# A change to a kernel

A Trainium2 kernel in raw Bass. Each change is traced through the code before it is run; then its result is given, and at the end why.

## The inputs

From the reference program:

~~~python
D_MODEL = 1024
BATCH = 1
SEQ = 512
DEPTH = 2
SSM_WIDTH = D_MODEL // 2
SSM_GROUP = 16
SSM_GROUPS = SSM_WIDTH // SSM_GROUP
SSM_STATE = 64
POOL_WIDTH = D_MODEL // 2
POOL_WINDOWS = (2, 4, 8, 16)
POOL_GROUP = POOL_WIDTH // len(POOL_WINDOWS)
HEAD_DIM = 64
N_HEADS = (D_MODEL // 2) // HEAD_DIM
N_KV_HEADS = 2
GQA_GROUP = N_HEADS // N_KV_HEADS
ATTN_WIDTH = N_HEADS * HEAD_DIM
KV_WIDTH = N_KV_HEADS * HEAD_DIM
BRANCH_WIDTH = D_MODEL // 2
N_BRANCH = 3
CMP_BLOCK = 32
CMP_STRIDE = 16
CMP_HIDDEN = 256
SEL_BLOCK = 64
SEL_TOP = 16
WINDOW = 512
Q_BLOCK = 64
ROPE_THETA = 10000.0
FF_HIDDEN = -(-8 * D_MODEL // (3 * 256)) * 256
DEEPNORM_ALPHA = (2 * DEPTH) ** 0.25
DEEPNORM_BETA = (8 * DEPTH) ** -0.25
LN_EPS = 1e-5
NEG = -1e30
IN_SIZES = (SSM_WIDTH, POOL_WIDTH, ATTN_WIDTH) + (KV_WIDTH,) * 6 + (3 * N_HEADS, N_BRANCH * D_MODEL)
IN_WIDTH = sum(IN_SIZES)
IN_OFFSETS = tuple(sum(IN_SIZES[:i + 1]) for i in range(len(IN_SIZES) - 1))
~~~

The reference program's inputs, by name, type and shape:

~~~text
x: float32 [1, 512, 1024]
positions: int32 [1, 512]
w_in: float32 [2, 1024, 5400]
ssm_a_re: float32 [2, 32, 64]
ssm_a_im: float32 [2, 32, 64]
ssm_log_dt: float32 [2, 32]
ssm_b_re: float32 [2, 32, 64, 16]
ssm_b_im: float32 [2, 32, 64, 16]
ssm_c_re: float32 [2, 32, 16, 64]
ssm_c_im: float32 [2, 32, 16, 64]
ssm_d: float32 [2, 512]
ssm_w_glu: float32 [2, 512, 1024]
pool_w: float32 [2, 4, 128, 128]
pool_scale: float32 [2, 512]
cmp_pos: float32 [2, 2, 32, 64]
cmp_w1: float32 [2, 2, 2048, 256]
cmp_b1: float32 [2, 2, 256]
cmp_w2: float32 [2, 2, 256, 64]
w_branch: float32 [2, 3, 512, 1024]
w_out: float32 [2, 1024, 1024]
ln_g: float32 [2, 2, 1024]
ln_b: float32 [2, 2, 1024]
ffn_w_in: float32 [2, 1024, 5632]
ffn_w_out: float32 [2, 2816, 1024]
~~~

## The kernel

This version passes the check below. Parts that the changes do not touch are left out, as marked.

~~~python
import math
from contextlib import ExitStack
import numpy as np
import concourse.bass as bass
from concourse import mybir
D, S, L, P = 1024, 512, 2, 128
KD = D // P
FF = 2816
KF = FF // P
HD, CH, NCMP, CSTR = 64, 256, 31, 16
NP = 32
SG, SC, SN = 32, 16, 64
# ... lines 13 to 39 left out
SM = {}
# ... lines 41 to 53 left out
def build_program(nc, wstream, w1s, smalls, norms, consts, xin, pos, out):
# ... lines 55 to 62 left out
    scr_k = nc.dram_tensor("scratch_k", (4, SC, 8, 2 * P), f32).ap()
# ... lines 64 to 120 left out
    identb = own("identb", [P, P], mybir.dt.bfloat16)
    dmaskb = own("dmaskb", [P, P], mybir.dt.bfloat16)
# ... lines 123 to 196 left out
    qhis, qlos = (qhi, qhi_b, qhi, qhi_b), (qlo, qlo_b[0], qlo, qlo_b[1])
    krh = place("krh", used["sm"][0] + SM["bre"][0], [P, 2, S], f32r)
    krl = place("krl", used["kro"][0], [P, 2, S], f32r)
# ... lines 200 to 216 left out
    with ctx:
        ps = ctx.enter_context(nc.psum_tensor("ps", [P, 8, S], f32))
# ... lines 219 to 252 left out
        s_psum, s_max, s_exp, s_ratio, p_first, p_second, s_tpsum, pt_first, pt_second, o_psum, o_hi, o_ready = (
            sem(n) for n in ("s_psum", "s_max", "s_exp", "s_ratio", "p_first", "p_second", "s_tpsum", "pt_first", "pt_second", "o_psum", "o_hi", "o_ready"))
# ... lines 255 to 279 left out
        def sbank(i):
            return 4 if i % 2 == 0 else 0
        def turned_at(i, kv):
            n = P * (i % 8 // 2 + 1)
            return (2, n * kv) if n <= S // 2 else (2 + kv, 0)
# ... lines 285 to 312 left out
        def _(sp):
# ... lines 314 to 321 left out
            for half in range(2):
                for g in range(4):
# ... lines 324 to 327 left out
                    part = slice(2 * half, 2 * half + 2), slice(2 * P * g, 2 * P * g + 2 * P)
# ... lines 329 to 331 left out
        def _(pool):
# ... lines 333 to 354 left out
            def cmul(orr, oi, ar, ai, br, bi, t1, t2):
                tt(t1, ar, br, MUL)
# ... lines 357 to 361 left out
                tt(t2, ai, br, MUL)
                pool.drain()
                return tt(oi, t1, t2, ADD)
            for l in range(L):
# ... lines 366 to 384 left out
                for w in (1, 2, 4):
                    lo, n = slice(1, w + 1), slice(w + 1, 2 * w + 1)
# ... lines 387 to 397 left out
                while 2 * w < NCH:
# ... lines 399 to 401 left out
                    old, new = slice(0, w), slice(w, 2 * w)
# ... lines 403 to 423 left out
        def _(pe):
# ... lines 425 to 436 left out
            def x_quarter(n, half, g, x_before):
                cols = slice(2 * P * half, 2 * P * half + 2 * P)
# ... lines 439 to 513 left out
            for l in range(L):
# ... lines 515 to 558 left out
                def s5_kernels(b, j):
# ... lines 560 to 562 left out
                    for q in range(2):
                        for g in range(4):
                            for par in range(2):
                                rows = slice(64 * par, 64 * par + 64)
                                m = pe.matmul(ps[2 * SC * g:2 * SC * g + SC, 2 + par, 0:P], bch[rows, q, 4 * j + g, :], wmats[j % 2][rows, q, g, 0:P],
# ... lines 568 to 583 left out
                def s5_outputs(b, j):
# ... lines 585 to 589 left out
                    if j:
                        pe.wait_ge(yfm_in, b)
                    tp, wm, u = toeps[j % 2], wmats[j % 2], u8s[j]
                    def o(gp, par, h):
                        if j == 3:
                            return ps[64 * h:64 * h + 64, 3 + 4 * par, 64 * gp:64 * gp + 64]
                        return ps[64 * h:64 * h + 64, 6 + par, 64 * gp:64 * gp + 64]
                    for gp in range(4):
                        for par in range(2):
                            for h in range(2):
                                pe.matmul(o(gp, par, h), u[:, 2 * gp + par, :], tp[:, 2 * gp + par, 64 * h:64 * h + 64], start=gp == 0, stop=False)
                    for gp in range(4):
                        for q in range(2):
                            for par in range(2):
                                rows = slice(64 * par, 64 * par + 64)
                                for h in range(2):
                                    m = pe.matmul(o(gp, par, h), hst[rows, q, gp, 0:NCH], wm[rows, q, gp, SC + 64 * h:SC + 64 * h + 64], start=False,
                                                  stop=gp == 3 and q == 1)
                    m.then_inc(y_psum, 1)
                def s5_back(b, bank):
                    pe.wait_ge(y8_ready, b + 2)
                    for t in range(4):
                        m = pe.transpose(ps[:, bank, P * t:P * t + P], y8[:, t, :, :].rearrange("p g c -> p (g c)"), ident)
                    m.then_inc(yt_psum, 1)
                def b1_evicted(i):
                    return ao + OB1 + i + 3
                def b1_slab(i):
                    if i == 1:
                        pe.wait_ge(vt_ready, l * 4 + 1)
                    if b1_bank(i) == 2:
                        pe.wait_ge(ka_copied, l * 4 + i // 3)
                    x_slab(hl_ + OB1 // 2, i, b1_bank(i), act_out_freed, b1_evicted(i - 2))
                a2_slab(3)
                pe.wait_ge(qgate_tanh, l + 1)
                pe.wait_ge(hid_copied, l + 1)
                for i in range(2):
                    for j in range(2):
                        rows = slice(64 * j, 64 * j + 2 * NP)
                        m = pe.transpose(ps[:, 6 + j, 2 * NP * i:2 * NP * i + 2 * NP], hidt[rows, P * i:P * i + P], ident[rows, rows])
                m.then_inc(hid_psum, 1)
                s5_turn(l * 4, 0)
                b1_slab(0)
                pe.wait_ge(vtok_ready, l + 1)
                s5_kernels(l * 4, 0)
                b1_slab(1)
                pe.wait_ge(hid_ready, l + 1)
                w2 = smv("w2", 4, HD)
                for h in range(2):
                    for m2 in range(2):
                        pe.matmul(ps[64 * h:64 * h + 64, 6, 0:NCMP], w2[:, m2, :], hgt[:, m2, NP * h:NP * h + NCMP],
                                  start=m2 == 0, stop=m2 == 1)
                for h in range(2):
                    for m2 in range(2):
                        m = pe.matmul(ps[NP * h:NP * h + NCMP, 7, 0:HD], hgt[:, 2 + m2, NP * h:NP * h + NCMP], w2[:, 2 + m2, :],
                                      start=m2 == 0, stop=m2 == 1)
                m.then_inc(kc_psum, 1)
                s5_states(l * 4, 0)
                b1_slab(2)
                b1_slab(3)
                s5_turn(l * 4 + 1, 1)
                for j in range(3):
                    s5_outputs(l * 4 + j, j)
                    s5_states(l * 4 + j + 1, j + 1)
                    pe.wait_ge(act_out_freed, b1_evicted(3 * j + 3))
                    s5_kernels(l * 4 + j + 1, j + 1)
                    if j == 2:
                        pe.matmul(ps[:, 5, :], cnv("rot"), qraw_a[:, :], start=True, stop=True).then_inc(qrot_psum, 1)
                    b1_slab(3 * j + 4)
                    s5_back(l * 4 + j, 6)
                    if j < 2:
                        b1_slab(3 * j + 5)
                        b1_slab(3 * j + 6)
                        s5_turn(l * 4 + j + 2, j + 2)
                def compressed_scores(j, bank):
                    q = att_bufs(j)[0]
                    for t in range(4):
                        m = pe.matmul(ps[:, bank, 2 * NP * t:2 * NP * t + 2 * NP], q[:, P * t:P * t + P], kct[:, :], start=True, stop=True)
                    m.then_inc(cs_psum, 1)
                def compressed_turned(j):
                    pc = att_bufs(j)[2]
# ... lines 670 to 687 stand in the diff
                    pe.wait_ge(p_second, l * 32 + (i + 1))
                    for k in range(t + 1):
                        for kv in range(2):
                            bank, at = turned_at(i, kv)
                            m = pe.transpose(ps[:, bank, at + P * k:at + P * k + P], prob[:, i % 3, kv, P * k:P * k + P], ident)
                    m.then_inc(s_tpsum, 1)
                def weighted(i):
                    j, t, br = i // 8, i % 8 // 2, i % 2
                    if i % 8 == 0:
                        pe.wait_ge(o_ready, l * 4 + (j + 1))
                    pe.wait_ge(pt_first, l * 32 + (i + 1))
                    if t > 1:
                        pe.wait_ge(pt_second, l * 16 + (4 * j + (i % 8 - 3)))
                    for k in range(t + 1):
                        for kv in range(2):
                            pe.matmul(ps[64 * kv:64 * kv + 64, 7, P * t:P * t + P], vtok[:, br, k, 64 * kv:64 * kv + 64],
                                      probt[:, i % 2, kv, P * k:P * k + P], start=i % 8 == 0 and k == 0, stop=False)
                    if i % 8 == 3:
                        pe.wait_ge(cs_tready, l * 4 + (j + 1))
                    if br and t:
                        for t2 in range(t) if t == 1 else ():
                            pe.matmul(ps[:, 7, P * t2:P * t2 + P], vct[:, :], pct[:, P * t2:P * t2 + P], start=False, stop=False)
                        m = pe.matmul(ps[:, 7, P * t:P * t + P], vct[:, :], pct[:, P * t:P * t + P], start=False, stop=i % 8 == 7)
                    if i % 8 == 7:
                        m.then_inc(o_psum, 1)
                def part_slab(n, k0, k1):
                    if k0 == 0:
                        pe.wait_ge(lo_ready, l * NSLAB + (n + 3))
                        pe.wait_ge(act_out_freed, ao + (n + 2))
                    m = products(6, n % 2, [(k, k) for k in range(k0, k1)], xh, xl, k0 == 0, k1 == KD)
                    if k1 == KD:
                        m.then_inc(slab_done, 1)
                pe.wait_ge(ka_copied, l * 4 + 4)
                pe.wait_ge(masks_ready, 2)
                pe.wait_ge(q_ready, l * 4 + 2)
                compressed_scores(0, 3)
                scores(0)
                pe.wait_ge(act_out_freed, b1_evicted(10))
                pe.wait_ge(x_state_taken, l * 4 + 4)
                scores(1)
                pe.wait_ge(yfm_in, l * 4 + 3)
                part_slab(OB1 + 11, 0, KD)
                def mix(g):
                    if g == 0:
                        pe.wait_ge(pool_ready, l + 1)
                    if g > 1:
                        pe.wait_ge(mix_ready, l * 4 + g)
                    pe.matmul(ps[:, mix_bank(g), :], smv("wpool", 4, P)[:, g, :], pla[:, g, :], start=True, stop=True).then_inc(mix_psum, 1)
                for i in range(32):
                    j, u = i // 8, i % 8
                    turned(i)
                    if u == 0 and j:
# ... lines 740 to 747 stand in the diff
                        pe.wait_ge(cs_taken, l * 4 + 1)
                        s5_outputs(l * 4 + 3, 3)
                    if i == 1:
                        s5_back(l * 4 + 3, 3)
                    if j < 3 or u < 6:
                        at, k0, k1 = unit_part(j, u)
                        part_slab(first_slab(j) + at, k0, k1)
                    else:
                        mix(2 * u - 12)
                        mix(2 * u - 11)
                    if i == 2:
                        pe.wait_ge(yfm_in, l * 4 + 4)
                    if u == 2:
                        compressed_turned(j)
                    if i == 0:
                        pe.wait_ge(y8_ready, l * 4 + 5)
                    weighted(i)
                four = [(k, k) for k in range(4)]
                four_up = [(4 + k, k) for k in range(4)]
                with pe.Fori(0, NGL // 2) as i:
                    h = hl_ + OGL // 2 + i
                    pe.wait_ge(ys_ready, l * 4 + 4)
                    pe.wait_ge(act_out_freed, ao + ACT_OUTS + 2)
                    for c in range(2):
                        pe.wait_ge(lo_ready, h * 2 + (c + 3))
                        pe.wait_ge(dve_out_freed, do + DGL + i * 4 + (2 * c + 2))
                        products(2 * c, c, four, ysh, ysl)
                        products(2 * c + 1, c, four_up, ysh, ysl).then_inc(slab_done, 1)
                pe.wait_ge(mix_ready, l * 4 + 5)
                pe.wait_ge(dve_out_freed, do + DC + 2)
                for c in range(2 * NC):
                    q, pr = c % 5, c // 5
                    first = do + DC + 8 * pr
                    bank = (0, 2, 0, 1, 2)[q]
                    if q in (2, 3):
                        x_slab(hl_ + OC // 2, c, bank, dve_out_freed, first + (4 + (q - 2) + 1))
                        continue
                    pe.wait_ge(lo_ready, l * NSLAB + OC + c + 3)
                    if q == 0:
                        pe.wait_ge(mg_tanh, l * 4 + pr + 1)
                    else:
                        pe.wait_ge(dve_out_freed, first + {1: 4, 4: 8}[q])
                    if c == 1:
                        pe.wait_ge(glu_ready, l * 4 + 4)
                    hi, lo = {0: (plh, pll), 1: (glh, gll), 4: (nsh, nsl)}[q]
                    products(bank, c % 2, four, hi, lo)
                    products(bank + 1, c % 2, four_up, hi, lo).then_inc(slab_done, 1)
                to_tokens(l * 2, l * NSLAB + OO, KD // 2, mgh, mgl, do + 4 + DF, mg_ready, lambda s: l * 4 + s + 1, xt)
                first_pair(l * 2 + 1, l * NSLAB + OF, xt)
                for c in (2, 3):
                    x_slab(hl_ + OF // 2, c, c, dve_out_freed, do + DF + (c + 1))
                with pe.Fori(0, NF // 4 - 1) as i:
                    for c in range(4):
                        h = hl_ + OF // 2 + 2 + i * 2
                        x_slab(h, c, c, dve_out_freed, do + DF + 4 + i * 4 + (c + 1))
                to_tokens(l * 2 + 1, l * NSLAB + OG, KF // 2, hh, hl, do + 4 + DVE_OUTS, ff_ready, lambda s: l * KF + 2 * s + 2, xt)
            turn_back(2 * L - 1, 1, xt)
        @block.scalar
        def _(act):
            def split_hi(h, c):
                act.wait_ge(raw_loaded[c % 2], (h + (c // 2 + 1)) * 16)
                act.wait_ge(slab_done, h * 2 + (c + 1))
                act.activation(whi[:, c % 2, :], raw[:, c % 2, :], ACT.Copy).then_inc(hi_ready, 1)
            def slab_out(h, c):
                act.wait_ge(slab_done, h * 2 + (c + 3))
            def deviations(n, half):
                pair = slice(2 * half, 2 * half + 2)
                act.wait_ge(ln_var, n * 2 + half + 1)
                act.activation(lnrs[:, pair], lnrs[:, pair], ACT.Sqrt).then_inc(ln_sd, 1)
            def normalized(n, half, rt):
                act.wait_ge(ln_scalars, n * 2 + half + 1)
                for t in (2 * half, 2 * half + 1):
                    for fh in (0, 1) if half and n < 2 * L - 1 else (1,):
                        x = act.activation(rt[:, t, S * fh:S * fh + S], ps[:, tile_bank(fh, t), :], ACT.Identity,
                                           bias=lnnb[:, t:t + 1], scale=lnrs[:, t:t + 1])
                    x.then_inc(ln_second, 1)
            def gained(n, half, g, rt, last):
                if last and g % 2:
                    return
                act.wait_ge(xt_psum, n * 8 + 4 * half + g + 1)
# ... lines 828 to 851 left out
            for q in range(4):
                part = slice(2 * (q // 2), 2 * (q // 2) + 2), slice(4 * P * (q % 2), 4 * P * (q % 2) + 4 * P)
# ... lines 854 to 860 left out
            for l in range(L):
# ... lines 862 to 941 left out
                def load_toep(b, j):
                    act.wait_ge(k_stored, b * 16 + 16)
                    rows = scr_k[j].rearrange("c g x -> (c g) x")
                    src = bass.AP(tensor=rows.tensor, offset=rows.offset + SC, ap=[[SC, TAP], [2 * P, SC * 8], [1, P]])
# ... lines 946 to 962 left out
                for j in range(2):
                    rows = slice(64 * j, 64 * j + 2 * NP)
                    x = act.activation(hidt[rows, :], ps[rows, 6, 0:CH], ACT.Copy)
# ... lines 966 to 1042 left out
                def exps(i):
                    n = P * (i % 8 // 2 + 1)
                    act.wait_ge(s_max, l * 32 + (i + 1))
                    for kv in range(2):
                        x = act.activation(prob[:, i % 3, kv, 0:n], ps[:, sbank(i) + kv, 0:n], ACT.Exp,
                                           bias=tiny[:, 28 + 8 * (i % 3) + kv:29 + 8 * (i % 3) + kv],
                                           accum_out=tiny[:, 30 + 8 * (i % 3) + kv:31 + 8 * (i % 3) + kv])
                    x.then_inc(s_exp, 1)
# ... lines 1051 to 1152 left out
        def _(dve):
# ... lines 1154 to 1160 left out
            def cmul(orr, oi, ar, ai, br, bi, t1, t2, conj=False, neg_i=False):
                tt(t1, ar, br, MUL)
# ... lines 1163 to 1167 left out
                tt(t2, ai, br, MUL)
# ... lines 1169 to 1172 left out
            def cmul4(orr, oi, ar, ai, br, bi, t, conj=False, taken=None):
                tt(t[0], ar, br, MUL)
                tt(t[1], ai, bi, MUL)
                tt(t[2], ar, bi, MUL)
                x = tt(t[3], ai, br, MUL)
                if taken is not None:
# ... lines 1179 to 1209 left out
            def variances(half):
                pair = slice(2 * half, 2 * half + 2)
                dve.drain()
                dve.tensor_scalar(lnrs[:, pair], lnmv[:, pair, 1], EPS / ALPHA ** 2, None, ADD).then_inc(ln_var, 1)
            def scalars(n, half):
                pair = slice(2 * half, 2 * half + 2)
# ... lines 1216 to 1281 left out
            def signed_phases():
                cosine_phase(sin_t[:, :], cos_t[:, :])
                dve.tensor_scalar(sin_t[:, :], sin_t[:, :], cnv("sgn"), None, MUL).then_inc(rope_arg, 1)
                dve.tensor_copy(identb[:, :], cnv("ident")).then_inc(masks_ready, 1)
                dve.tensor_copy(dmaskb[:, :], cnv("dmask")).then_inc(masks_ready, 1)
                dve.memset(kct[:, :], 0.0)
                dve.memset(vct[:, :], 0.0)
            for q in range(4):
                dve.wait_ge(x_hi, q + 1)
                v = slice(4 * (q % 2), 4 * (q % 2) + 4), slice(2 * P * (q // 2), 2 * P * (q // 2) + 2 * P)
# ... lines 1292 to 1297 left out
            for l in range(L):
# ... lines 1299 to 1359 left out
                def input_mats(b, j):
# ... lines 1361 to 1367 left out
                    vmat, g4 = vmats[j % 2], slice(4 * j, 4 * j + 4)
# ... lines 1369 to 1407 left out
                def key_parts():
                    dve.drain()
                    dve.tensor_copy(krh[:, :, :], kro[:, :, :])
                    dve.drain()
                    tt(krl[:, :, :], kro[:, :, :], krh[:, :, :].bitcast(f32), SUB)
                def scan(b, j):
                    g4 = slice(4 * j, 4 * j + 4)
# ... lines 1415 to 1450 left out
                for h in range(2):
                    rows = slice(HD * h, HD * h + HD)
                    dve.tensor_scalar(kct[rows, NP * h:NP * h + NCMP], ps[rows, 6, 0:NCMP], 0.5, None, MUL)
                for h in range(2):
                    rows = slice(NP * h, NP * h + NCMP)
                    x = dve.tensor_scalar(vct[rows, HD * h:HD * h + HD], ps[rows, 7, 0:HD], 0.5, None, MUL)
# ... lines 1457 to 1478 left out
                def query_parts(j):
                    q = att_bufs(j)[0]
                    dve.drain()
                    dve.tensor_copy(qhis[j][:, :], q[:, :])
                    dve.drain()
                    tt(qlos[j][:, :], q[:, :], qhis[j][:, :].bitcast(f32), SUB).then_inc(q_ready, 1)
# ... lines 1485 to 1511 left out
                def max_part(i):
                    n = P * (i % 8 // 2 + 1)
                    dve.wait_ge(s_psum, l * 32 + (i + 1))
                    dve.tensor_reduce(tiny[:, 28 + 8 * (i % 3):30 + 8 * (i % 3)], ps[:, sbank(i):sbank(i) + 2, 0:n], AX.X, MAX,
                                      negate=True).then_inc(s_max, 1)
                def scale(i):
                    j, t, br = i // 8, i % 8 // 2, i % 2
                    n = P * (t + 1)
                    sums, rat = tiny[:, 30 + 8 * (i % 3):32 + 8 * (i % 3)], tiny[:, 52 + 2 * (i % 3):54 + 2 * (i % 3)]
                    dve.wait_ge(s_exp, l * 32 + (i + 1))
                    dve.reciprocal(rat, sums)
                    dve.drain()
                    tt(rat, rat, gq[:, t, 6 * j + 1 + br:6 * j + 5 + br:3], MUL).then_inc(s_ratio, 1)
# ... lines 1525 to 1687 left out
def packed(v):
# ... lines 1689 to 1694 left out
    for l in range(L):
# ... lines 1696 to 1729 left out
        br = [w_br[l, 0], w_br[l, 1], w_br[l, 2][heads]]
        for m in range(0, 8, 2):
            for b in (1, 0):
                put(chunks(br[b], cols(P * m)), chunks(br[b], cols(P * (m + 1))))
            for c in (0, 1):
                put(chunks(w_in[l], cols(gate0 + P * (16 + m + c))))
            put(chunks(br[2], cols(P * m)), chunks(br[2], cols(P * (m + 1))))
        def by_tokens(w):
            rows = w.reshape(-1, 2, P, 2, 4, P).transpose(3, 0, 2, 1, 4, 5)
            for half in rows:
# ... lines 1740 to 1766 left out
    g24 = [2304 + b * 8 + kv * 4 + j for j in range(4) for kv in range(2) for b in range(3)]
# ... lines 1768 to 1817 left out
~~~

## The check

Each version is built for the chip and then run in the instruction-level simulator with its race detector on. The run must end, and the outputs must be finite and agree with the reference within bounds. A version can fail by a data race, a semaphore race, a deadlock, NaN or inf, wrong values, a read of memory that it has not written, or a refusal by the build. The simulator fills memory that was never written with NaN and refuses most reads of bytes that still belong to an earlier tile. The race detector takes semaphore waits and drains, with what follows from them, as order. Queue order serves between TensorE's matmuls and transposes, except in the row-tile case below; on another engine it does not order a compute instruction's write after an earlier compute instruction's read, whatever the distance. It also counts as data races, when nothing orders them, two engines on one PSUM bank and 32-partition quadrant, reads included; two matmuls from different row tiles of one tiling mode into one bank and quadrant; and two Pool instructions in which different Q7 cores both read or both write the same 16 partitions, the cores being counted from each operand's start partition. A wait on an engine's compute instruction covers its earlier compute instructions. Most reads of SBUF or PSUM bytes last written under another tensor's name are refused, padding included.

## Change 1, to the kernel above

~~~diff
--- before.py
+++ after.py
@@ -670,18 +670,21 @@
                     for t in range(4):
                         m = pe.transpose(ps[0:2 * NP, 3, P * t:P * t + P], pc[:, t, :, :].rearrange("p v n -> p (v n)"), ident)
                     m.then_inc(cs_tpsum, 1)
-                def scores(i):
-                    t, br = i % 8 // 2, i % 2
-                    n = P * (t + 1)
-                    qh, ql = qhis[i // 8], qlos[i // 8]
-                    for a, b in ((qh, krh), (ql, krh), (qh, krl)):
+                def scores(*units):
+                    for i in units:
+                        t, br = i % 8 // 2, i % 2
+                        n = P * (t + 1)
+                        qh, ql = qhis[i // 8], qlos[i // 8]
+                        for a, b in ((qh, krh), (ql, krh), (qh, krl)):
+                            for kv in range(2):
+                                rows = slice(64 * kv, 64 * kv + 64)
+                                pe.matmul(ps[:, sbank(i) + kv, 0:n], a[rows, P * t:P * t + P], b[rows, br, 0:n],
+                                          start=a is qh and b is krh, stop=False)
+                    for i in units:
+                        t = i % 8 // 2
                         for kv in range(2):
-                            rows = slice(64 * kv, 64 * kv + 64)
-                            pe.matmul(ps[:, sbank(i) + kv, 0:n], a[rows, P * t:P * t + P], b[rows, br, 0:n],
-                                      start=a is qh and b is krh, stop=False)
-                    for kv in range(2):
-                        m = pe.matmul(ps[:, sbank(i) + kv, P * t:n], identb[:, :], dmaskb[:, :], start=False, stop=True)
-                    m.then_inc(s_psum, 1)
+                            m = pe.matmul(ps[:, sbank(i) + kv, P * t:P * t + P], identb[:, :], dmaskb[:, :], start=False, stop=True)
+                        m.then_inc(s_psum, 1)
                 def turned(i):
                     t = i % 8 // 2
                     pe.wait_ge(p_first, l * 32 + (i + 1))
@@ -740,8 +743,9 @@
                         compressed_scores(j, 3)
                     if u == 6 and j < 3:
                         pe.wait_ge(q_ready, l * 4 + (j + 3))
-                    if i < 30:
-                        scores(i + 2)
+                    if i < 30 and i % 2 == 0:
+                        pe.wait_ge(s_exp, l * 32 + (i + 2))
+                        scores(i + 2, i + 3)
                     if u == 2:
                         pe.wait_ge(cs_ready, l * 4 + (j + 1))
                     if i == 0:
~~~

### Trace

1. The hunks in order.
 - Hunk 1a: `scores(i)` becomes `scores(*units)`. It touches PSUM banks `sbank(i)` and `sbank(i)+1`, and reads `qhis`, `qlos`, `krh`, `krl`.
 - Hunk 1b: the mask matmuls from `identb` and `dmaskb` move behind the products of every unit in the call. The slice `P*t:n` becomes `P*t:P*t+P`, and `s_psum` rises once per unit.
 - Hunk 2: `scores(i + 2)` on every trip becomes `scores(i + 2, i + 3)` on even trips, behind a new PE wait `s_exp >= l*32 + i + 2`.

2. Coverage of units. The prologue still calls `scores(0)` and `scores(1)` singly, which the star signature accepts as one-element tuples. Trip 0 gives 2 and 3, trip 2 gives 4 and 5, trip 14 gives 16 and 17, and trip 28 gives 30 and 31. Trip 30 fails `i < 30`. Each layer therefore makes 32 increments of `s_psum`, in ascending unit order, matching `dve.wait_ge(s_psum, l * 32 + (i + 1))`.

3. Mask slice. With n = P*(t+1), `P*t:n` and `P*t:P*t+P` are the same columns. The second loop recomputes `t` from its own `i`, so no value leaks from the first loop. For units 2 and 3, t = 1 and the mask lands on columns 128:256 of banks 4, 5, 0 and 1. `n` is not used in the second loop.

4. Accumulation flags. Do two groups open at once spoil each other? The Trainium skill's PSUM page says that `first_mm` clears one 2 KiB bank over the written quadrants. Units 2 and 3 use banks {4,5} and {0,1}, and kv separates the two banks of each pair. Each bank gets one `start` (qh with krh), two more products and then the mask. The mask addresses columns that the same group has written, so it adds. No bank sees a second start before its mask.

5. Row tiles. The kv = 0 products sit in rows 0:64 and go to banks 4 and 0; the kv = 1 products sit in rows 64:128 and go to 5 and 1. Two row tiles of the half-array mode never share a bank in the new order. The mask matmul spans all 128 rows, a different tiling mode. This closes by `ps[:, sbank(i) + kv, 0:n]`.

6. Bank reuse for unit i+2 (banks of unit i). Trip i first runs `turned(i)`, which waits for `p_first` and `p_second` of unit i. Those follow the scaling of `prob`, which needs `exps(i)` to have read the banks. The stronger new wait `s_exp >= l*32+i+2` also covers `exps(i)`, since ACT increments after each unit.

7. Bank reuse for unit i+3 (banks of unit i+1). Is unit i+1 still being read? At i = 0, l = 0 the wait is `s_exp >= 2`, which `exps(1)` supplies after reading banks 0 and 1. `max_part(1)` read them on VectorE before its `s_max`, which `exps(1)` waited for with `act.wait_ge(s_max, l * 32 + (i + 1))`. At i = 28 the wait is 30, from unit 29. At l = 1, i = 0 it is 34, again from unit 1 of that layer. Both readers are ordered before the PE write. Without this wait banks 0 and 1 would race; with it they do not.

8. Other tenants of banks 0, 1, 4 and 5 in the loop. `part_slab` uses 6, `turned_at` gives 2 and 3, `compressed_scores` 3, `s5_outputs(…, 3)` 3 and 7, and `weighted` 7. Banks 0 and 1 were freed before the prologue's `scores(1)`. `mix_bank` is left out; mix runs on trips 30 and 31, after every score in both orders, and unit 31's products are now issued a trip earlier.

9. `prob` slot. `exps(i+3)` writes `prob[:, (i+3) % 3]`, the slot of unit i. Has `turned(i)` finished reading it? PE issues `turned(i)` before `scores(i+2, i+3)`. The TensorE page says that matmuls complete in program order, so `s_psum` of unit i+3 covers those transposes. `s_psum` leads to `max_part(i+3)`, then `s_max`, then `exps(i+3)`. For i = 0: unit 3 takes slot 0, and `turned(0)` is behind it. Units 1, 2 and 3 occupy slots 1, 2 and 0, so three slots are just enough.

10. `tiny` slots. `max_part(3)` writes columns 28:30, read by `exps(0)`; `exps(3)` writes 30:32, read by `dve.reciprocal(rat, sums)` of unit 0; `scale(3)` writes 52:54, used in scaling unit 0's `prob`. Each of these old accesses precedes `s_exp`, `s_ratio` or `p_first`/`p_second` of unit 0, on which `turned(0)` waits. The chain `turned(0)`, `s_psum` 4, `s_max` 4, `s_exp` 4 orders each new write. `s_ratio`, raised by the ratio multiply that follows the reciprocal on VectorE, covers the reciprocal. The middle trip i = 14 gives unit 17 slot 2, that of unit 14, with the same chain.

11. Query operands. Units 8 and 9 are issued on trip 6, where u == 6 waits for `q_ready >= l*4+3` before the scores; both read `qhis[1]`. Trips 14 and 22 do the same for groups 2 and 3. Unit 7, last reader of `qhis[0]`, is now issued on trip 4 rather than 5, earlier than before. `s_psum` of a unit still comes after all its products, so a rewrite that waits for that count stays safe. `krh` and `krl` do not change inside the loop.

12. Semaphore race. `s_psum` has PE as its producer and `s_exp` has ACT, each in one in-order stream. The new wait is monotone, and no clear appears. PE may later see a higher `s_exp`; the `>=` stays correct.

13. Deadlock. The new wait blocks PE on trip i until `exps(i+1)`. Its needs are `s_psum` of unit i+1, issued on trip i-2 or in the prologue, then `max_part(i+1)` on DVE. The slot of unit i+1 was freed by `turned(i-2)`. None of these needs PE work behind the wait. A cycle needs ACT or DVE to place unit i+1 after something that consumes PE work issued behind the wait, such as `part_slab(i)`, `weighted(i)` or, at i = 0, `s5_outputs(…, 3)`. The unit loops of ACT and DVE are left out. `s_tpsum` of `turned(i)` is raised before the wait, so a probt copy ahead of `exps(i+1)` is still served. So is a compressed softmax: `compressed_scores(j, 3)` also precedes the wait. The printed lines give no cycle.

14. Trips 1, 3, … lose only a scores call and no wait. On them `turned(i)` needs unit i, produced by the previous pair, for example trip 3 from trip 0. Weighted's `pt_first` wait is unchanged, so bank 2 and the probt slots keep their order.

15. Weighing. Values are unchanged, since each bank has the same sequence of adds. The riskiest new access is the write of unit i+3 into banks 0 and 1 while unit i+1 may be in use, closed by `pe.wait_ge(s_exp, l * 32 + (i + 2))`. The three-slot reuse closes through `turned(i)`. The remaining doubt is the hidden ACT/DVE order, which could give a deadlock. The forecast is a pass.

Verdict before the run: it passes the check (chance of passing: 80 in 100).

### Result

The version passed the check.

## Why change 1 passed

A near version failed with a data race:

~~~text
PsumBankConflict: PSUM bank conflict (core 0): PE WRITE(ps) and the earlier Activation READ(ps) both use PSUM bank 0, partitions 0-31, and nothing orders them: the earlier instruction is Activation instruction #183 and engine PE is only synchronized with Activation instructions through #182.
Prior Instruction I-9014 : ACT Activation wait:S[s_max]>=4 out=[dt.float32@prob_126_set:[[3072, 128], [1, 256]], dt.float32@tiny_81_set+30:[[64, 128], [1, 1]]] in=[dt.float32@ps_set:[[4096, 128], [1, 256]], dt.float32@tiny_81_set+28:[[64, 128], [1, 1]], 1, 0] func=ActivationFunctionType.Exp 
[cut]
~~~

From that version to this one:

~~~diff
--- before.py
+++ after.py
@@ -745,4 +745,5 @@
                         pe.wait_ge(q_ready, l * 4 + (j + 3))
                     if i < 30 and i % 2 == 0:
+                        pe.wait_ge(s_exp, l * 32 + (i + 2))
                         scores(i + 2, i + 3)
                     if u == 2:
~~~

Unit `i + 3` goes to the bank pair of unit `i + 1`, and is issued on trip `i`. From trip 2 on, `turned(i)` waits only for `prob` of unit `i`, so by itself it does not show that `exps(i + 1)` has finished reading that pair. The added `pe.wait_ge(s_exp, l * 32 + (i + 2))` does: `exps(i + 1)` raises `s_exp` to that value after both its reads. It also covers `max_part(i + 1)`, because `exps` first waits for `s_max`.

The near version lacks exactly that line. Its message names an ACT Exp with `wait:S[s_max]>=4`, 256 columns and `tiny` column 28. By `8 * (i % 3)` and `l * 32 + (i + 1)` this is unit 3 in layer 0, kv 0, reading bank 0. The PE instruction is cut. It is likely the first product of unit 5, issued by `scores(4, 5)` on trip 2, when `turned(2)` vouched only for unit 2. That fits "only synchronized with Activation instructions through #182" against #183. With the line, trip 2 waits for `s_exp >= 4`, which `exps(3)` supplies.

The deciding rule is the checker's and the Trainium skill's PSUM page's: two engines on one bank and quadrant need an order, reads included.

The trace in hindsight. The forecast was right. Step 7 decided it: unit i+3 reuses the banks of unit i+1, and the new wait orders the write after both readers. Its statement that banks 0 and 1 would race without the wait is borne out, though the message shows unit 3's read (trip 2), not unit 1's read at the trip 0 it worked through. The counts in steps 2, 7, 9, 11 and 13 recount correctly: 2 + 15 × 2 = 32 units, waits of 2, 30 and 34.

Steps 6, 8, 10 and 13 rested partly on left-out lines: the scaling of `prob`, `mix_bank`, and the ACT and DVE loop order. The pass settles the deadlock doubt of step 13 and the other doubts for the simulator; a run on a chip is not run.

To carry over. When work for two units is issued together ahead of a rotating PSUM bank pair, check that the wait covers the last reader of the later unit's banks as well, since a wait that vouches for the earlier unit need not reach it.
